# A change to a kernel

A Trainium2 kernel in raw Bass. Each change is traced through the code before it is run; then its result is given, and at the end why.

## The inputs

From the reference program:

~~~python
D_MODEL = 1024
BATCH = 1
SEQ = 1024
DEPTH = 1
DEC_BATCH = 8
DEC_SEQ = 16
PAST_LEN = 1024
CHUNK = 64
GMLP_CHUNK = 128
GMLP_WIDTH = D_MODEL // 2
GMLP_HEADS = 4
GMLP_HEAD_DIM = GMLP_WIDTH // GMLP_HEADS
SSM_WIDTH = D_MODEL - GMLP_WIDTH
SSM_GROUP = 16
SSM_GROUPS = SSM_WIDTH // SSM_GROUP
SSM_STATE = 64
MIX_WIDTH = GMLP_WIDTH + SSM_WIDTH
IN_WIDTH = 2 * GMLP_WIDTH + SSM_WIDTH
N_EXPERTS = 16
N_EXPERT_GROUPS = 4
EXPERTS_PER_GROUP = N_EXPERTS // N_EXPERT_GROUPS
TOP_K = 2
D_EXPERT = D_MODEL // 2
EPS = 1e-6
DT_MIN = 1e-3
DT_MAX = 1e-1
kernel_name = 'hybrid_gmlp_s5_moe_stream_step'
F32 = jnp.float32
~~~

The reference program's inputs, by name, type and shape:

~~~text
x_prompt: float32 [1, 1024, 1024]
x_sample: float32 [8, 16, 1024]
c_prompt: float32 [1, 1024]
c_sample: float32 [8, 1024]
state_s5_re: float32 [1, 8, 32, 64]
state_s5_im: float32 [1, 8, 32, 64]
w_ada: float32 [1, 1024, 6144]
b_ada: float32 [1, 6144]
g_norm_mix: float32 [1, 1024]
g_norm_ffn: float32 [1, 1024]
w_in: float32 [1, 1024, 1536]
gmlp_v_gain: float32 [1, 512]
gmlp_w_spatial: float32 [1, 4, 128, 128]
gmlp_b_spatial: float32 [1, 4, 128]
s5_a_re: float32 [1, 32, 64]
s5_a_im: float32 [1, 32, 64]
s5_log_dt: float32 [1, 32]
s5_b_re: float32 [1, 32, 64, 16]
s5_b_im: float32 [1, 32, 64, 16]
s5_c_re: float32 [1, 32, 16, 64]
s5_c_im: float32 [1, 32, 16, 64]
s5_d: float32 [1, 32, 16]
s5_w_glu: float32 [1, 512, 512]
s5_b_glu: float32 [1, 512]
w_out: float32 [1, 1024, 1024]
w_router: float32 [1024, 16]
b_router: float32 [16]
w_gate: float32 [1, 16, 1024, 512]
w_up: float32 [1, 16, 1024, 512]
w_down: float32 [1, 16, 512, 1024]
g_final: float32 [1024]
~~~

## The kernel

This version passes the check below. Parts that the changes do not touch are left out, as marked.

~~~python
import math
from contextlib import ExitStack
import concourse.bass as bass
from concourse import mybir
ALU = mybir.AluOpType
ACT = mybir.ActivationFunctionType
AX = mybir.AxisListType
# ... lines 8 to 13 stand in the diff
SEQ, DB, DS = 1024, 8, 16
NT = (SEQ + DB * DS) // P
TP = SEQ // P
TOK = NT * P
NC = 1 + DB
GW = D // 2
# ... lines 20 to 26 left out
SB = 2
NE, NG, EG = 16, 4, 4
DE = D // 2
KE = DE // P
BN = 192
HB = BN // 2
CAP = TOK
ROUNDS = CAP // BN
# ... lines 35 to 40 stand in the diff
TWO_PI_MID = 0.0019340515136718750
TWO_PI_LO = 2 * math.pi - TWO_PI_HI - TWO_PI_MID
assert CAP % BN == 0 and L * SQ == P
def hybrid_step(nc, x_prompt, x_sample, c_prompt, c_sample, state_re, state_im, w_ada, b_ada, g_mix, g_ffn,
                w_in, v_gain, w_sp, b_sp, a_re, a_im, log_dt, b_re, b_im, c_re, c_im, d_skip, w_glu, b_glu,
                w_out, w_router, b_router, w_gate, w_up, w_down, g_final,
                y_prompt, y_sample, sp_re, sp_im, ss_re, ss_im, v_new):
    ctx = ExitStack()
    with ctx:
        def sb(name, shape, dt=F32):
            return ctx.enter_context(nc.sbuf_tensor(name, shape, dt))
        def sem(name):
            return ctx.enter_context(nc.semaphore(name))
        ctx.enter_context(nc.allow_non_contiguous_dma(reason="small parameter tables"))
        ub_d = nc.dram_tensor("ub_scratch", (GW, L, CH), F32).ap()
        y_d = nc.dram_tensor("y_scratch", (GW, L, CH), F32).ap()
        h2_d = nc.dram_tensor("h2_scratch", (TOK, D), F32).ap()
# ... lines 58 to 63 stand in the diff
        for name, n in sizes.items():
            off[name] = at
            at += n
        def area(region, start, *shape, parts=P):
            n = math.prod(shape)
            a = off[region] + start
            flat = arena[0:parts, a:a + n]
            if len(shape) == 1:
                return flat
            names = ["i", "j", "k", "l"][:len(shape)]
            return flat.rearrange("p (" + " ".join(names) + ") -> p " + " ".join(names),
                                  **dict(zip(names[1:], shape[1:])))
        ring = area("RW", 0, 3, KD, 512)
        hT = area("RA", 0, KD, TOK)
        H = area("RA", 0, 2, PR, CH)
        Y = area("RA", 4608, SG, CH)
        dtmp = area("RC", 0, SG, SQ)
        uT = area("RB", 0, KG, TOK)
        vn = area("RC", 0, NT, GW)
        bT = area("RC", 0, KG, TOK)
        ubT = area("RD", 0, 2, L, CH)
        U = area("RE", 0, SG, CH)
        yT = area("RE", 0, KG, L * CH)
# ... lines 87 to 93 stand in the diff
        crow = area("RB", 768, 4, P)
        wsrow = area("RB", 1280, GH, P)
# ... lines 96 to 102 stand in the diff
        cc = area("RT", 2048, 2, PR, SQ)
        arows = area("RD", 1024, 512, parts=NC)
        EH = area("RT", 512, 2, PR, SS)
        wS = area("RT", 0, GH, P)
        bnat = area("RB", 1792, 2, PR, SQ)
        wtmp = area("RC", 0, 2, PR, L + 1, SQ)[:, 0]
        wtmp2 = area("RC", 2304, PR, L + 1, SQ)
        KT = area("RE", 0, SG, P, parts=SQ)
        gnat = area("RT", 0, 2, SB, L, SQ)
        gt = area("RT", 512, 2, SB, P)
        tm = area("RT", 1024, 6, SB, P)
        bc = area("RG", 0, 6, D)
        gfb = area("RD", 0, 2, D)
        h2r = area("RA", 0, 2, D)
        h2T = area("RA", 2048, 2, KD, P)
        wtm = area("RA", 4096, 2, 512)
        ytm = area("RD", 0, 2, 288)
# ... lines 120 to 133 stand in the diff
        rt = area("RC", 0, 16, NT * NE)
        ident = sb("ident", [P, P])
        tri = sb("tri", [P, P], BF16)
        ones = sb("ones", [P, P], BF16)
        modT = sb("modT", [P, 48, NC])
        Am = sb("Am", [P, KD, NC])
        Af = sb("Af", [P, KD, NC])
        vecT = sb("vecT", [P, 68])
        cT = sb("cT", [P, NC, KD])
# ... lines 143 to 152 left out
        st = sb("st", [P, 6, NT])
        bn6 = sb("bn6", [P, 2, 6])
        wr = sb("wr", [P, KD, NE])
        brt = sb("brt", [P, NE])
        mv = sb("mv", [P, NT, 2])
        small = area("RC", 2304, 20, NT)
        ohb = sb("ohb", [P, NT, NE], BF16)
        ebase = sb("ebase", [P, NE])
        iot = sb("iot", [1, EXTRA])
        etab = sb("etab", [1, NE])
        lst = sb("lst", [P, 2, NT], I32)
# ... lines 164 to 184 stand in the diff
            def link(ins):
                count[0] += 1
# ... lines 187 to 191 left out
        ORDER = [("ada", c) for c in range(4)] + [("in", 2), ("in", 1), ("in", 0)] \
# ... lines 193 to 202 left out
        def x_tile(t):
            return x_rows[t] if t < TP else xs_rows
        def c_rows(eng, r, c_in):
            for h in range(2):
                for gg in range(8):
                    src = c_in[0, 16 * h + 2 * gg:16 * h + 2 * gg + 2].rearrange("a q p -> q a p")
                    eng.dma_start(crow[16 * gg:16 * gg + 16, 2 * r + h].rearrange("q (a p) -> q a p", a=2), src).then_inc(S["ld_c"], 16)
        @block.sync
        def _(sp):
            sp.dma_start(rows[0:8, 0], c_prompt.rearrange("a (k p) -> (a k) p", p=P)).then_inc(S["ld_vec"], 16)
            sp.dma_start(rows[8:72, 0], c_sample.rearrange("a (k p) -> (a k) p", p=P)).then_inc(S["ld_vec"], 16)
            sp.dma_start(rows[0:48, 1], b_ada.rearrange("a (k p) -> (a k) p", p=P)).then_inc(S["ld_vec"], 16)
# ... lines 215 to 243 stand in the diff
                sp.dma_start(dst, fin[:, t % 2]).then_inc(S[f"y_done{t % 2}"], 16)
            sp.wait_ge(S["y_done0"], 16 * 5)
            sp.wait_ge(S["y_done1"], 16 * 4)
            sp.wait_ge(S["fs_out"], 64)
            sp.wait_ge(S["v_out"], 16)
        @block.gpsimd
        def _(gp):
# ... lines 251 to 260 left out
            gp.dma_start(arow[0:PR, 0], a_re[0].rearrange("(g a) p -> g (a p)", a=2)).then_inc(S["ld_s5"], 16)
            gp.dma_start(arow[0:PR, 1], a_im[0].rearrange("(g a) p -> g (a p)", a=2)).then_inc(S["ld_s5"], 16)
            for r, (s_in, b_in) in enumerate(((state_re, b_re), (state_im, b_im))):
                gp.dma_start(srow[:, r], s_in[0].rearrange("b (g a) p -> (b g) (a p)", a=2)).then_inc(S["ld_s5"], 16)
                gp.dma_start(bnat[:, r], b_in[0].rearrange("(g a) p q -> (a p) g q", a=2)).then_inc(S["ld_s5"], 16)
            for a in range(2):
                gp.dma_start(q[SS * a:SS * a + SS, 0], log_dt[0].rearrange("(g a) -> a g", a=2)[a].partition_broadcast(SS)).then_inc(S["ld_s5"], 16)
            gp.dma_start(dq[:, :], d_skip[0].rearrange("g q -> q g")).then_inc(S["ldq"], 16)
# ... lines 269 to 277 stand in the diff
            gp.dma_start(list_d.rearrange("(p n) a -> p (n a)", p=P), zi).then_inc(S["list_zero"], 16)
            gp.wait_ge(S["w_table"], 1)
            for s in range(PR // SB):
                sl = slice(SB * s, SB * s + SB)
                if s == 0:
                    gp.wait_ge(S["xt_ps"], NT)
# ... lines 284 to 288 left out
                for r in range(2):
# ... lines 290 to 292 left out
                    b1 = bb[:, 1 - r, sl].unsqueeze(2).to_broadcast([P, SB, L, SQ])
# ... lines 294 to 296 left out
                    last = g.tensor_tensor(gnat[:, r], t0, t1, ALU.subtract if r == 0 else ALU.add)
                    if r == 0:
                        lk(last)
                    else:
                        last.then_inc(S["g_nat"], 1)
# ... lines 302 to 307 stand in the diff
                for k in range(2):
                    gp.indirect_dma_start(out=list_d, out_offset=bass.IndirectOffsetOnAxis(ap=lst[:, k, t:t + 1], axis=0),
                                          in_=tokid[:, t:t + 1], in_offset=None).then_inc(S["scat"], 16)
            gp.wait_ge(S["scat"], 16 * 2 * NT)
            gp.wait_ge(S["h2_out0"], 16 * 5)
            gp.wait_ge(S["h2_out1"], 16 * 4)
# ... lines 314 to 320 stand in the diff
                gp.sem_inc(S["idx_seen"], 1)
                for h in range(2):
# ... lines 323 to 331 stand in the diff
                    gp.wait_ge(S["comb_used"], t - 1)
                for k in range(2):
                    gp.indirect_dma_start(out=YA[:, t % 2, k], out_offset=None, in_=ys_d,
                                          in_offset=bass.IndirectOffsetOnAxis(ap=lst[:, k, t:t + 1], axis=0)).then_inc(S[f"comb_in{t % 2}"], 16)
        @block.scalar
        def _(act):
            a = nc.scalar
            lk = chained(act, S["chain_s"])
            act.dma_start(wsrow, w_sp[0].rearrange("h i j -> i h j")).then_inc(S["ld_mlp"], 16)
# ... lines 341 to 348 stand in the diff
                    act.wait_ge(S["ada_ps"], c)
                a.copy(arows, B[c % 2][0:NC, :]).then_inc(S["ada_rows"], 1)
# ... lines 351 to 356 stand in the diff
            a.copy(aT[:, :, :], B[1][:, 0:32].rearrange("p (r g) -> p r g", r=2)).then_inc(S["cond_t"], 1)
            a.copy(h0[:, :, :, :], B[1][:, 128:384].rearrange("p (r b g) -> p r b g", r=2, b=DB)).then_inc(S["cond_t"], 1)
            a.copy(cc, B[2][:, :].rearrange("p (r g q) -> p r g q", r=2, g=PR)).then_inc(S["cond_t"], 1)
            act.wait_ge(S["ld_s5"], 16 * 8)
# ... lines 361 to 364 left out
            a.activation(q[:, 5], q[:, 2], ACT.Exp, scale=float(L)).then_inc(S["dt_in"], 1)
            act.wait_ge(S["ang_in"], 1)
            a.activation(q[:, 8], q[:, 6], ACT.Sin).then_inc(S["cs_in"], 1)
            a.activation(q[:, 9], q[:, 7], ACT.Sin).then_inc(S["cs_in"], 1)
            for c in range(1, 4):
# ... lines 370 to 377 stand in the diff
                if t + 1 < NT:
# ... lines 379 to 392 stand in the diff
                if tb == 0 and j >= 2:
                    act.wait_ge(S[f"ub_out{j % 2}"], 16 * (j // 2))
                a.copy(ubT[:, j % 2, :, 48 * tb:48 * tb + 48],
# ... lines 396 to 413 left out
            act.dma_start(vgain, v_gain[0].partition_broadcast(P)).then_inc(S["ld_gain"], 16)
            act.dma_start(bsp, b_sp[0].partition_broadcast(P)).then_inc(S["ld_gain"], 16)
# ... lines 416 to 419 left out
            a.activation(st[:, 2], st[:, 3], ACT.Sqrt, bias=eps[:, 0:1]).then_inc(S["std_v"], 1)
# ... lines 421 to 427 left out
            for r in range(2):
                a.copy(H[:, r, :, 0:SS], EH[:, r]).then_inc(S["e_out"], 1)
            act.wait_ge(S["e_out"], 3)
            for s in range(PR // SB):
# ... lines 432 to 434 left out
                a.copy(gt, B[2 + s % 2][:, :].rearrange("p (r g m) -> p r g m", r=2, g=SB)).then_inc(S["g_sb"], 1)
                modulation_rows(4 + s)
            act.wait_ge(S["ws_zero"], 1)
            act.wait_ge(S["ws_done"], 2)
            for b in range(DB):
                act.dma_start(wS[DS * b:DS * b + DS, :, DS * b:DS * b + DS], wT[0:DS, :, 0:DS]).then_inc(S["wdiag"], 16)
# ... lines 441 to 453 left out
            a.copy(fsr, B[2][:, :].rearrange("p (r m) -> p r m", r=4)).then_inc(S["fs_sb"], 1)
# ... lines 455 to 458 left out
            act.wait_ge(S["v_done"], 1)
            act.dma_start(v_new[0].rearrange("b s d -> (b s) d"), vn[:, NT - 1]).then_inc(S["v_out"], 16)
            act.wait_ge(S["mix_ps"], NT)
            act.wait_ge(S["mod_all"], 1)
            def widen(dst, src, first):
                a.copy(dst.rearrange("p (k b s) -> p k b s", k=KD, b=DB),
                       src[:, first:first + KD, 1:NC].unsqueeze(3).to_broadcast([P, KD, DB, DS])).then_inc(S["wide_in"], 1)
# ... lines 466 to 479 left out
            act.dma_start(X1[:, 0:TP], x_prompt[0].rearrange("(t p) d -> p t d", p=P)).then_inc(S["ld_xres"], 16)
            act.dma_start(X1[:, TP], xs_rows).then_inc(S["ld_xres"], 16)
# ... lines 482 to 496 left out
            for t in range(NT):
                act.wait_ge(S["x1_done"], t + 1)
                lk(a.activation(junk_h, X1[:, t], ACT.Square, accum_out=st[:, 0, t:t + 1]))
                a.activation(st[:, 1, t:t + 1], st[:, 0, t:t + 1], ACT.Sqrt, scale=1.0 / D, bias=eps[:, 0:1]).then_inc(S["ss_done"], 1)
                if t:
                    h2_columns(t - 1)
            h2_columns(NT - 1)
# ... lines 504 to 529 stand in the diff
                a.activation(st[:, 1, t:t + 1], st[:, 0, t:t + 1], ACT.Sqrt, scale=1.0 / D, bias=eps[:, 0:1]).then_inc(S["fin_rs"], 1)
        @block.tensor
        def _(pe):
            T = nc.tensor
            pe.wait_ge(S["consts"], 1)
            pe.wait_ge(S["ld_vec"], 16 * 6)
            T.transpose(B[0][:, 0:68], rows[0:68, 1], ident[0:68, 0:68])
            T.transpose(B[0][:, 128:200], rows[0:72, 0], ident[0:72, 0:72]).then_inc(S["cols_t"], 1)
            pe.wait_ge(S["ld_mlp"], 16 * 3)
# ... lines 539 to 541 left out
            def modulation(c):
                w = arrived(pe, ("ada", c))
                if c >= 2:
                    pe.wait_ge(S["ada_sb"], c - 1)
                for k in range(KD):
                    last = T.matmul(B[c % 2][0:NC, :], cT[:, :, k], w[:, k], start=(k == 0), stop=(k == KD - 1))
                last.then_inc(S["ring_used"], 1)
# ... lines 549 to 553 left out
            def turned(x, t, banks):
                for k in range(KD):
                    last = T.transpose(B[banks + k // 4][:, P * (k % 4):P * (k % 4) + P], x[:, P * k:P * k + P], ident[:, :])
                return last
            pe.wait_ge(S["cond_done"], 2)
            modulation(0)
            pe.wait_ge(S["ld_s5"], 16 * 8)
            pe.wait_ge(S["ld_c"], 16 * 32)
# ... lines 562 to 572 left out
            pe.wait_ge(S["ada_sb"], 4)
            pe.wait_ge(S["ws_done"], 1)
            for t in range(NT):
                pe.wait_ge(S["x_norm"], t + 1)
# ... lines 577 to 583 stand in the diff
            for n in range(12):
                j, tb = divmod(n, 3)
                if n >= 4:
                    pe.wait_ge(S["ub_sb"], n - 3)
                for k in range(KD):
                    last = T.matmul(B[4 + n % 4][:, 0:384], w[:, k, P * j:P * j + P], hT[:, k, 384 * tb:384 * tb + 384],
                                    start=(k == 0), stop=(k == KD - 1))
                last.then_inc(S["ub_ps"], 1)
            pe.wait_ge(S["ub_ps"], 12)
            pe.sem_inc(S["ring_used"], 1)
# ... lines 594 to 613 left out
            pe.sem_inc(S["ring_used"], 1)
# ... lines 615 to 625 left out
            pe.sem_inc(S["ring_used"], 1)
# ... lines 627 to 638 left out
            for s in range(PR // SB):
# ... lines 640 to 642 left out
                for r in range(2):
                    for i in range(SB):
                        for lo in (0, SS):
                            last = T.matmul(B[4 + 2 * (s % 2) + r][lo:lo + SS, CH * i:CH * i + CH], gt[:, r, i, lo:lo + SS],
# ... lines 647 to 649 left out
                    g_turned(s + 1)
                modulation(4 + s)
# ... lines 652 to 662 stand in the diff
                    last = T.matmul(B[t % 2][:, P * h:P * h + P], vn[:, t, P * h:P * h + P], (wT if t < TP else wS)[:, h],
                                    start=True, stop=True)
                last.then_inc(S["mix_ps"], 1)
# ... lines 666 to 671 stand in the diff
                    pe.wait_ge(S["y_sb"], n - 1)
                o = B[4 + 2 * (n % 2) + g % 2][:, CH * (gp % 3):CH * (gp % 3) + CH]
                T.matmul(o, MT[:, g], U[:, g], start=True, stop=False)
                for r in range(2):
# ... lines 676 to 681 stand in the diff
            for r in range(2):
                last = T.transpose(B[2][0:PR, P * (2 + r):P * (2 + r) + P], fs[:, r, 0], ident[:, :])
# ... lines 684 to 686 left out
            def spread(n, src, first, own):
                if n >= 2:
                    pe.wait_ge(S["bc_sb"], n - 1)
                if n % 2:
                    pe.wait_ge(S["wide_in"], n // 2 + 1)
# ... lines 692 to 711 left out
            pe.sem_inc(S["ring_used"], 1)
# ... lines 713 to 718 left out
            def h2_turn(t):
# ... lines 720 to 722 left out
                turned(h2r[:, t % 2], t, 0).then_inc(S["h2t_ps"], 1)
# ... lines 724 to 742 left out
            pe.sem_inc(S["ring_used"], 1)
            pe.sem_inc(S["ring_used"], 1)
# ... lines 745 to 750 left out
            T.matmul(B[3][:, 0:NT * NE], tri[:, :], oh, start=True, stop=False)
            for d in range(1, NT):
                T.matmul(B[3][:, NE * d:NT * NE], ones[:, :], oh[:, 0:(NT - d) * NE], start=False, stop=(d == NT - 1))
            for t in range(NT):
                last = T.matmul(B[2][:, 256:256 + NE], ones[:, :], oh[:, NE * t:NE * t + NE], start=(t == 0), stop=(t == NT - 1))
# ... lines 756 to 761 stand in the diff
                    for k in range(KD):
                        last = T.transpose(B[4 + 2 * h + k // 4][:, HB * (k % 4):HB * (k % 4) + HB], XR[:, h, P * k:P * k + P],
                                           ident[0:HB, 0:HB])
                    last.then_inc(S["xt2_ps"], 1)
# ... lines 766 to 799 stand in the diff
            lk = chained(dve, S["chain_v"])
            def tt(o, a, b, op):
                return v.tensor_tensor(o, a, b, op)
            dve.wait_ge(S["ws_done"], 1)
            v.memset(wT[64:P, :, 0:64], 0.0).then_inc(S["ws_done"], 1)
# ... lines 805 to 829 left out
            def modulation(c):
                dve.wait_ge(S["ada_ps"], c + 1)
                tt(modT[:, 4 * c:4 * c + 4], B[c % 2][:, 0:4 * NC].rearrange("p (j c) -> p j c", j=4),
                   vecT[:, 4 * c:4 * c + 4].unsqueeze(2).to_broadcast([P, 4, NC]), ALU.add).then_inc(S["ada_sb"], 1)
            for c in range(4):
                modulation(c)
            dve.wait_ge(S["ada_sb"], 4)
            v.scalar_tensor_tensor(out=Am[:, :, :], in0=modT[:, 8:16], scalar=1.0,
                                   in1=vecT[:, 48:56].unsqueeze(2).to_broadcast([P, KD, NC]),
                                   op0=ALU.add, op1=ALU.mult).then_inc(S["am_done"], 1)
# ... lines 840 to 846 stand in the diff
                    x_normalised(t + 1)
                dve.wait_ge(S["xt_ps"], t + 1)
# ... lines 849 to 853 left out
                else:
                    for k in range(KD):
                        src = B[2 * (t % 2) + k // 4][:, P * (k % 4):P * (k % 4) + P].rearrange("p (b s) -> p b s", b=DB)
# ... lines 857 to 916 left out
            v.scalar_tensor_tensor(out=W[:, 1], in0=wtmp, scalar=-1.0, in1=wtmp2, op0=ALU.mult,
                                   op1=ALU.subtract).then_inc(S["w_table"], 1)
# ... lines 919 to 923 left out
            for t in range(NT):
# ... lines 925 to 927 left out
                v.tensor_copy(st[:, 3, t:t + 1], mv[:, t, 1:2]).then_inc(S["stats_v"], 1)
            dve.wait_ge(S["std_v"], 1)
            dve.wait_ge(S["ld_gain"], 32)
# ... lines 931 to 934 left out
            last.then_inc(S["v_done"], 1)
# ... lines 936 to 939 left out
            while n < P:
                u = tuple(q[:, 11 + r].unsqueeze(2).to_broadcast([P, PR, n]) for r in range(2))
                if n == SS:
                    dve.sem_inc(S["e_done"], 1)
# ... lines 944 to 953 left out
            dve.sem_inc(S["e_out"], 1)
            dve.wait_ge(S["e_out"], 3)
            for s in range(PR // SB):
                sl = slice(SB * s, SB * s + SB)
# ... lines 958 to 984 left out
            dve.wait_ge(S["ada_sb"], 12)
# ... lines 986 to 1003 left out
            last.then_inc(S["h_done"], 1)
            for t in range(NT):
                dve.wait_ge(S["mix_ps"], t + 1)
                if t:
                    dve.wait_ge(S["mix_sb"], t)
                src = B[t % 2][:, :]
# ... lines 1010 to 1023 left out
            dve.wait_ge(S["ld_xres"], 32)
            dve.wait_ge(S["bc_sb"], 6)
            dve.wait_ge(S["y_out"], 16 * L)
            for t in range(NT):
                c = 0 if t < TP else 1
                for h in range(2):
                    n = 2 * t + h
                    sl = slice(512 * h, 512 * h + 512)
                    dve.wait_ge(S["wo_ps"], n + 1)
                    tt(wtm[:, h], B[4 + n % 4][:, :], bc[:, 4 + c, sl], ALU.mult).then_inc(S["wo_used"], 1)
# ... lines 1034 to 1056 left out
            tt(r3[0], r3[0], spread(col(0)), ALU.subtract).then_inc(S["e_in"], 1)
# ... lines 1058 to 1093 left out
            nb, cum, shift = rt[:, 10, 0:NE], rt[:, 11, 0:NE], rt[:, 12, 0:NE]
# ... lines 1095 to 1109 left out
            for k in range(2):
                lk(tt(rt[:, 8], rt[:, 6 + k], rt[:, 9], ALU.mult))
                lk(v.tensor_reduce(col(5), r3[8], AX.X, ALU.add))
# ... lines 1113 to 1116 left out
            big = rt[0:1, 13:15].rearrange("p a b -> p (a b)")[:, 0:EXTRA * NE].rearrange("p (x e) -> p x e", e=NE)
            lk(tt(big, cum[0:1].unsqueeze(1).to_broadcast([1, EXTRA, NE]), iot[:, :].unsqueeze(2).to_broadcast([1, EXTRA, NE]), ALU.is_le))
            lk(v.tensor_copy(b64[:, 0:NE], etab[:, :]))
            lk(v.tensor_reduce(b64[:, NE:MAXB], big, AX.X, ALU.add))
# ... lines 1121 to 1143 stand in the diff
                dve.wait_ge(S[f"comb_in{t % 2}"], 32 * (t // 2) + 32)
                y0, y1 = YA[:, t % 2, 0], YA[:, t % 2, 1]
# ... lines 1146 to 1150 left out
                dve.sem_inc(S["comb_used"], 1)
# ... lines 1152 to 1173 left out
    for i, shape in enumerate(_OUTS):
# ... lines 1175 to 1178 left out
~~~

## The check

Each version is built for the chip and then run in the instruction-level simulator with its race detector on. The run must end, and the outputs must be finite and agree with the reference within bounds. A version can fail by a data race, a semaphore race, a deadlock, NaN or inf, wrong values, a read of memory that it has not written, or a refusal by the build. The simulator fills memory that was never written with NaN and refuses most reads of bytes that still belong to an earlier tile. The race detector takes semaphore waits and drains, with what follows from them, as order. Queue order serves between TensorE's matmuls and transposes, except in the row-tile case below; on another engine it does not order a compute instruction's write after an earlier compute instruction's read, whatever the distance. It also counts as data races, when nothing orders them, two engines on one PSUM bank and 32-partition quadrant, reads included; two matmuls from different row tiles of one tiling mode into one bank and quadrant; and two Pool instructions in which different Q7 cores both read or both write the same 16 partitions, the cores being counted from each operand's start partition. A wait on an engine's compute instruction covers its earlier compute instructions. Most reads of SBUF or PSUM bytes last written under another tensor's name are refused, padding included.

## Change 1, to the kernel above

~~~diff
--- before.py
+++ after.py
@@ -8,6 +8,7 @@
 F32 = mybir.dt.float32
 I32 = mybir.dt.int32
 BF16 = mybir.dt.bfloat16
+F32R = mybir.dt.float32r
 P = 128
 D = 1024
 KD = D // P
@@ -35,6 +36,7 @@
 EXTRA = 2 * TOK // (BN + 1)
 MAXB = NE + EXTRA
 LROWS = (MAXB + 1) * BN
+SLOTS, SLW = 2 * KE + KE, D
 EPS = 1e-6
 PI = math.pi
 TWO_PI_HI = 6.28125
@@ -58,6 +60,7 @@
         list_d = nc.dram_tensor("list_scratch", (LROWS, 1), I32).ap()
         ys_d = nc.dram_tensor("expert_rows", (MAXB * BN, D), F32).ap()
         sizes = dict(RA=9216, RB=4608, RC=4608, RD=2304, RE=4608, RF=4608, RG=4096, RT=2560, RW=12288)
+        arena_at = -(-nc.sbuf_base // 32) * 32
         arena = sb("arena", [P, sum(sizes.values())])
         off = {}
         at = 0
@@ -87,7 +90,7 @@
         W = area("RF", 0, 2, PR, L + 1, SQ)
         X1 = area("RE", 0, NT, D)
         MT = area("RG", 0, SG, P)
-        xin = area("RT", 0, 2, D)
+        xin = [area("RT", 0, D), area("RT", D, D), area("RC", 0, D), area("RC", D, D)]
         rows = area("RB", 0, 2, P)
         arow = area("RB", 256, 2, P)
         srow = area("RB", 512, 2, P)
@@ -96,7 +99,7 @@
         junk_x = area("RB", 2304, 512).bitcast(BF16)
         junk_h = area("RA", 5120, 512).bitcast(BF16)
         zi = area("RB", 2816, LROWS // P).bitcast(I32)
-        zf = area("RD", 1536, 512)
+        zf = area("RT", 2048, 512)
         vgain = area("RD", 1536, GW)
         bsp = area("RD", 512, GH, P)
         smp = area("RT", 1024, 6, PR, DB)
@@ -120,14 +123,22 @@
         gtm = area("RD", 0, 2, SB, L * SQ).rearrange("p i s (l q) -> p i s l q", l=L)
         mtm = area("RD", 1024, GH, P)
         fsr = area("RD", 1536, 4, P)
-        wg = area("RW", 0, KD, DE)
-        wu = area("RW", 4096, KD, DE)
-        wd = area("RW", 8192, KE, D)
         XR = area("RB", 0, 2, D, parts=HB)
         OUT = area("RB", 2048, 2, D, parts=HB)
-        xT = area("RA", 0, KD, BN)
-        heT = area("RA", 1536, KE, BN)
-        sil = area("RA", 2304, 2, BN)
+        gate = area("RC", 3072, 2, BN)
+        up = area("RC", 3072 + 2 * BN, 2, BN)
+        sil = area("RC", 3072 + 4 * BN, 2, BN)
+        he = area("RC", 3072 + 6 * BN, 2, BN)
+        def rounded(name, region, start, *shape, dt=F32R):
+            return nc.alloc_sbuf_tensor_at(name, [P, *shape], dt, offset=arena_at + 4 * (off[region] + start))
+        w_raw = [rounded(f"w_raw{n}", "RW", n * SLW, SLW, dt=F32)[:, :] for n in range(SLOTS)]
+        w_lo = [rounded(f"w_lo{n}", "RW", n * SLW, SLW)[:, :] for n in range(SLOTS)]
+        w_hi = [rounded(f"w_hi{n}", "RA", n * SLW, SLW)[:, :] if n < 9 else rounded(f"w_hi{n}", "RG", D + (n - 9) * SLW, SLW)[:, :]
+                for n in range(SLOTS)]
+        x_hl = rounded("x_hl", "RC", 0, KD, 2, BN)
+        he_hl = rounded("he_hl", "RT", 0, 2, KE, HB + P)
+        SLICE_ORDER = [("gate", 0), ("up", 0), ("gate", 1), ("up", 1), ("gate", 2), ("up", 2), ("gate", 3), ("up", 3)] \
+            + [("down", f) for f in range(KE)]
         YA = area("RW", 0, 2, 2, D)
         fin = area("RW", 4096, 2, D)
         gfin = area("RG", 0, D)
@@ -164,21 +175,22 @@
         tokid = sb("tokid", [P, NT], I32)
         gates = sb("gates", [P, 2, NT])
         tab = sb("tab", [1, 32], I32)
-        nblk = sb("nblk", [1, 1], I32)
+        nblk = sb("nblk", [1, 2], I32)
         idx = sb("idx", [HB, 2], I32)
         eps = sb("eps", [P, 1])
         b64 = area("RC", 2560, 32, parts=1)
         B = [ctx.enter_context(nc.psum_tensor(f"bank{i}", [P, 512], F32)) for i in range(8)]
-        names = ("ys_zero idx_seen wide_in ws_zero ld_gain ld_vec ld_s5 ld_c ld_mlp ld_x0 ld_x1 ld_w0 ld_w1 ld_w2 ld_xres ld_gates "
+        names = ("ys_zero idx_seen wide_in ws_zero ld_gain ld_vec ld_s5 ld_c ld_mlp ld_x0 ld_x1 ld_x2 ld_x3 ld_w0 ld_w1 ld_w2 ld_xres ld_gates "
                  "consts zeroed cols_t cond_t s5_t ws_t cond_done cT_done w_table kt_ps kt_sb kt_done mt_placed "
                  "ada_rows ada_ps ada_sb am_done sq_done x_rs x_norm x_used xt_ps ht_sb_v ht_sb_s ring_used ub_ps ub_sb ub_out0 ub_out1 u_in "
                  "v_ps v_gelu v_done v_out uu_ps u_sb e_done g_nat g_ps g_sb v5_ps v5_used h_done ws_done "
                  "mix_ps mix_sb y_ps y_sb y_out y_in glu_ps sig_sb b_done bc_ps bc_sb wo_ps wo_used x1_done ss_done rs_done "
                  "h2_rows h2_out0 h2_out1 h2t_ps h2t_sb lg_ps exp_done e_in oh_done pre_ps pos_done list_zero scat tab_done "
-                 "idx_in rows_in xt2_ps xt2_sb gate_ps up_ps silu_done he_done gu_free wd_free ld_gu ld_wd down_ps out_sb out_d rows_free "
+                 "idx_in rows_in xt2_ps xt2_sb gate_done up_done he_full silu_done he_done w_used hi_done lo_done xh_done down_ps out_sb out_d rows_free "
                  "comb_in0 comb_in1 comb_used fin_ss fin_rs fin_done y_done0 y_done1 fs_t fs_sb fs_out chain_v chain_s chain_g chain_p smp wdiag "
                  "x_scale e_out dt_in mg_in ang_in cs_in stats_v std_v ldq mod_all").split()
         S = {n: sem(n) for n in names}
+        LDS = [sem(f"ld_slice{n}") for n in range(SLOTS)]
         block = ctx.enter_context(nc.Block())
         def chained(eng, s):
             count = [0]
@@ -215,29 +227,33 @@
             sp.dma_start(rows[48:56, 1], g_mix.rearrange("a (k p) -> (a k) p", p=P)).then_inc(S["ld_vec"], 16)
             sp.dma_start(rows[56:64, 1], g_ffn.rearrange("a (k p) -> (a k) p", p=P)).then_inc(S["ld_vec"], 16)
             sp.dma_start(rows[64:68, 1], b_glu.rearrange("a (k p) -> (a k) p", p=P)).then_inc(S["ld_vec"], 16)
-            c_rows(sp, 1, c_im)
             for n in range(3):
                 kind, c = ORDER[n]
                 sp.dma_start(ring[:, n], cols(WSRC[kind], c)).then_inc(LDW[n], 16)
+                if n == 1:
+                    c_rows(sp, 1, c_im)
             for n in range(3, len(ORDER)):
                 kind, c = ORDER[n]
                 sp.wait_ge(S["ring_used"], n - 2)
                 dst = ring[:, n % 3, 0:4] if kind == "glu" else ring[:, n % 3]
                 sp.dma_start(dst, cols(WSRC[kind], c)).then_inc(LDW[n % 3], 16)
-            for i in range(1):
-                sp.wait_ge(S["ring_used"], len(ORDER))
-                sp.dma_start(wg, w_gate[0, 0].rearrange("(k p) n -> p k n", p=P)).then_inc(S["ld_gu"], 16)
-                sp.dma_start(wu, w_up[0, 0].rearrange("(k p) n -> p k n", p=P)).then_inc(S["ld_gu"], 16)
-                sp.dma_start(wd, w_down[0, 0].rearrange("(k p) n -> p k n", p=P)).then_inc(S["ld_wd"], 16)
+            def slices(e, used):
+                for n, (kind, f) in enumerate(SLICE_ORDER):
+                    if used is not None:
+                        sp.wait_ge(S["w_used"], used + n + 1)
+                    if kind == "down":
+                        sp.dma_start(w_raw[n], w_down[0, e].rearrange("a (f p) n -> p (a f) n", p=P)[:, f]).then_inc(LDS[n], 16)
+                    else:
+                        w = w_gate if kind == "gate" else w_up
+                        src = w[0, e].rearrange("a (k p) n -> p (a k) n", p=P)[:, :, P * f:P * f + P]
+                        sp.dma_start(w_raw[n].rearrange("p (k n) -> p k n", k=KD), src).then_inc(LDS[n], 16)
+            sp.wait_ge(S["ring_used"], len(ORDER))
+            slices(slice(0, 1), None)
             sp.wait_ge(S["tab_done"], 1)
             n_blocks = sp.value_load(nblk[0:1, 0:1], min_val=NE, max_val=NE + EXTRA)
             with sp.Fori(1, n_blocks) as i:
                 e = sp.value_load(tab[0:1, bass.ds(i, 1)], min_val=0, max_val=NE - 1)
-                sp.wait_ge(S["gu_free"], i)
-                sp.dma_start(wg, w_gate[0, bass.ds(e, 1)].rearrange("a (k p) n -> p (a k) n", p=P)).then_inc(S["ld_gu"], 16)
-                sp.dma_start(wu, w_up[0, bass.ds(e, 1)].rearrange("a (k p) n -> p (a k) n", p=P)).then_inc(S["ld_gu"], 16)
-                sp.wait_ge(S["wd_free"], i)
-                sp.dma_start(wd, w_down[0, bass.ds(e, 1)].rearrange("a (k p) n -> p (a k) n", p=P)).then_inc(S["ld_wd"], 16)
+                slices(bass.ds(e, 1), SLOTS * (i - 1))
             for t in range(NT):
                 sp.wait_ge(S["fin_done"], t + 1)
                 dst = y_prompt[0].rearrange("(t p) d -> t p d", p=P)[t] if t < TP else y_sample.rearrange("b s d -> (b s) d")
@@ -269,9 +285,6 @@
             g.memset(MT, 0.0).then_inc(S["zeroed"], 1)
             lk(g.memset(zi, 0))
             g.iota(tokid[:, :], pattern=[[P, NT]], base=0, channel_multiplier=1).then_inc(S["zeroed"], 1)
-            lk(g.memset(zf, 0.0))
-            gp.dma_start(ys_d[NE * BN:MAXB * BN].rearrange("(p a) (b n) -> p (a b) n", p=64, n=512),
-                         zf[0:64].unsqueeze(1).to_broadcast([64, EXTRA * BN // 64 * 2, 512])).then_inc(S["ys_zero"], 16)
             g.iota(ebase[:, :], pattern=[[BN, NE]], base=0, channel_multiplier=0, allow_small_or_imprecise_dtypes=True).then_inc(S["zeroed"], 1)
             g.iota(iot[:, :], pattern=[[1, EXTRA]], base=0, channel_multiplier=0, allow_small_or_imprecise_dtypes=True).then_inc(S["zeroed"], 1)
             g.iota(etab[:, :], pattern=[[1, NE]], base=0, channel_multiplier=0, allow_small_or_imprecise_dtypes=True).then_inc(S["zeroed"], 1)
@@ -302,6 +315,11 @@
                         gp.wait_ge(S["g_nat"], s + 1)
             gp.wait_ge(S["g_ps"], PR // SB)
             g.memset(wS, 0.0).then_inc(S["ws_zero"], 1)
+            gp.wait_ge(S["mix_ps"], NT)
+            gp.wait_ge(S["h_done"], 1)
+            lk(g.memset(zf, 0.0))
+            gp.dma_start(ys_d[NE * BN:MAXB * BN].rearrange("(p a) (b n) -> p (a b) n", p=64, n=512),
+                         zf[0:64].unsqueeze(1).to_broadcast([64, EXTRA * BN // 64 * 2, 512])).then_inc(S["ys_zero"], 16)
             gp.wait_ge(S["list_zero"], 16)
             gp.wait_ge(S["pos_done"], 1)
             for t in range(NT):
@@ -314,7 +332,7 @@
             gp.wait_ge(S["tab_done"], 1)
             n_blocks = gp.value_load(nblk[0:1, 0:1], min_val=NE, max_val=NE + EXTRA)
             gp.sem_inc(S["rows_free"], 1)
-            with gp.Fori(0, n_blocks + 1) as i:
+            with gp.Fori(0, n_blocks) as i:
                 gp.wait_ge(S["rows_free"], i + 1)
                 gp.dma_start(idx[:, :], list_d[bass.ds(i * BN, BN)].rearrange("(h p) a -> p (h a)", p=HB)).then_inc(S["idx_in"], 16)
                 gp.wait_ge(S["idx_in"], 16 * i + 16)
@@ -323,9 +341,10 @@
                     gp.indirect_dma_start(out=XR[:, h], out_offset=None, in_=h2_d,
                                           in_offset=bass.IndirectOffsetOnAxis(ap=idx[:, h:h + 1], axis=0)).then_inc(S["rows_in"], 16)
                 gp.wait_ge(S["rows_in"], 32 * i + 32)
+            gp.wait_ge(S["ys_zero"], 16)
             gp.wait_ge(S["out_d"], 32 * n_blocks + 16)
             gp.sem_inc(S["idx_seen"], 1)
-            gp.wait_ge(S["wd_free"], n_blocks)
+            gp.wait_ge(S["w_used"], SLOTS * n_blocks)
             gp.sem_inc(S["idx_seen"], 1)
             for t in range(NT):
                 if t >= 2:
@@ -341,8 +360,6 @@
             act.dma_start(wr[:, :, :], w_router.rearrange("(k p) n -> p k n", p=P)).then_inc(S["ld_mlp"], 16)
             act.dma_start(brt[:, :], b_router.partition_broadcast(P)).then_inc(S["ld_mlp"], 16)
             c_rows(act, 0, c_re)
-            for t in range(2):
-                act.dma_start(xin[:, t], x_tile(t)).then_inc(S[f"ld_x{t}"], 16)
             def modulation_rows(c):
                 act.wait_ge(S["ring_used"], place["ada", c] + 1)
                 if c:
@@ -351,6 +368,8 @@
             act.wait_ge(S["cols_t"], 1)
             a.activation(cT[:, :, :], B[0][:, 128:200].rearrange("p (j k) -> p j k", k=KD), ACT.Silu).then_inc(S["cond_done"], 1)
             a.copy(vecT[:, :], B[0][:, 0:68]).then_inc(S["cond_done"], 1)
+            for t in range(4):
+                act.dma_start(xin[t], x_tile(t)).then_inc(S[f"ld_x{t}"], 16)
             act.wait_ge(S["ws_t"], 1)
             a.copy(wT[:, :, :], B[3][:, :].rearrange("p (h i) -> p h i", h=GH)).then_inc(S["ws_done"], 1)
             act.wait_ge(S["s5_t"], 1)
@@ -370,8 +389,8 @@
                 modulation_rows(c)
             act.wait_ge(S["consts"], 3)
             def x_sumsq(t):
-                act.wait_ge(S[f"ld_x{t % 2}"], 16 * (t // 2 + 1))
-                lk(a.activation(junk_x, xin[:, t % 2], ACT.Square, accum_out=st[:, 0, t:t + 1]))
+                act.wait_ge(S[f"ld_x{t % 4}"], 16 * (t // 4 + 1))
+                lk(a.activation(junk_x, xin[t % 4], ACT.Square, accum_out=st[:, 0, t:t + 1]))
                 a.activation(st[:, 1, t:t + 1], st[:, 0, t:t + 1], ACT.Sqrt, scale=1.0 / D, bias=eps[:, 0:1]).then_inc(S["sq_done"], 1)
             x_sumsq(0)
             for t in range(NT):
@@ -379,14 +398,13 @@
                     x_sumsq(t + 1)
                 act.wait_ge(S["am_done"], 1)
                 act.wait_ge(S["xt_ps"], t + 1)
-                if t + 2 < NT:
-                    act.dma_start(xin[:, t % 2], x_tile(t + 2)).then_inc(S[f"ld_x{t % 2}"], 16)
+                if t + 4 < NT:
+                    act.dma_start(xin[t % 4], x_tile(t + 4)).then_inc(S[f"ld_x{t % 4}"], 16)
                 if t < TP:
                     for k in range(4, KD):
                         last = a.activation(hT[:, k, P * t:P * t + P], B[2 * (t % 2) + k // 4][:, P * (k % 4):P * (k % 4) + P],
                                             ACT.Identity, scale=Am[:, k, 0:1], bias=modT[:, k, 0:1])
                     last.then_inc(S["ht_sb_s"], 1)
-            act.wait_ge(S["ys_zero"], 16)
             for n in range(12):
                 j, tb = divmod(n, 3)
                 act.wait_ge(S["ub_ps"], n + 1)
@@ -504,26 +522,45 @@
             act.dma_start(gfin, g_final.partition_broadcast(P)).then_inc(S["ld_gates"], 16)
             act.wait_ge(S["e_in"], 1)
             a.activation(rt[:, 1], rt[:, 0], ACT.Exp).then_inc(S["exp_done"], 1)
+            def high_parts(i, *slots):
+                for n in slots:
+                    act.wait_ge(LDS[n], 16 * i + 16)
+                    a.copy(w_hi[n], w_raw[n]).then_inc(S["hi_done"], 1)
+            act.wait_ge(S["h2_out0"], 16 * 5)
+            act.wait_ge(S["h2_out1"], 16 * 4)
+            high_parts(0, *range(8))
             act.wait_ge(S["tab_done"], 1)
             n_blocks = act.value_load(nblk[0:1, 0:1], min_val=NE, max_val=NE + EXTRA)
-            def rows_to_columns(i):
-                for h in range(2):
-                    act.wait_ge(S["xt2_ps"], 2 * i + h + 1)
-                    for m in range(2):
-                        last = a.copy(xT[:, 4 * m:4 * m + 4, HB * h:HB * h + HB],
-                                      B[4 + 2 * h + m][:, 0:4 * HB].rearrange("p (k n) -> p k n", k=4))
-                    last.then_inc(S["xt2_sb"], 1)
-            rows_to_columns(0)
-            with act.Fori(0, n_blocks) as i:
+            last_block = act.value_load(nblk[0:1, 1:2], min_val=NE - 1, max_val=NE + EXTRA - 1)
+            def rows_to_columns(i, h):
+                act.wait_ge(S["xt2_ps"], 2 * i + h + 1)
+                for m in range(2):
+                    last = a.copy(x_hl[:, 4 * m:4 * m + 4, 0, HB * h:HB * h + HB],
+                                  B[4 + 2 * h + m][:, 0:4 * HB].rearrange("p (k n) -> p k n", k=4))
+                last.then_inc(S["xh_done"], 1)
+            def block_on_act(i, more):
                 for f in range(KE):
-                    act.wait_ge(S["gate_ps"], KE * i + f + 1)
-                    if f >= 2:
-                        act.wait_ge(S["he_done"], KE * i + f)
-                    a.activation(sil[:, f % 2], B[f % 2][:, 0:BN], ACT.Silu).then_inc(S["silu_done"], 1)
-                rows_to_columns(i + 1)
+                    here = (i, 8 + 2 * f) if f < 2 else (i + 1, 2 * f - 4)
+                    split = f < 2 or more
+                    if split:
+                        high_parts(here[0], here[1])
+                    act.wait_ge(S["gate_done"], KE * i + f + 1)
+                    a.activation(sil[:, f % 2], gate[:, f % 2], ACT.Silu).then_inc(S["silu_done"], 1)
+                    if split:
+                        high_parts(here[0], here[1] + 1)
+                if more:
+                    rows_to_columns(i + 1, 0)
+                    high_parts(i + 1, 4)
+                    rows_to_columns(i + 1, 1)
+                    high_parts(i + 1, 5, 6, 7)
                 for h in range(2):
                     act.wait_ge(S["out_sb"], 2 * i + h + 2)
                     act.dma_start(ys_d[bass.ds(i * BN + HB * h, HB)], OUT[:, h]).then_inc(S["out_d"], 16)
+            for h in range(2):
+                rows_to_columns(0, h)
+            with act.Fori(0, last_block) as i:
+                block_on_act(i, True)
+            block_on_act(last_block, False)
             for t in range(NT):
                 act.wait_ge(S["fin_ss"], t + 1)
                 lk(a.activation(junk_h, X1[:, t], ACT.Square, accum_out=st[:, 0, t:t + 1]))
@@ -577,7 +614,7 @@
                 if t >= 2:
                     pe.wait_ge(S["ht_sb_v"], t - 1)
                     pe.wait_ge(S["ht_sb_s"], t - 1)
-                turned(xin[:, t % 2], t, 2 * (t % 2)).then_inc(S["xt_ps"], 1)
+                turned(xin[t % 4], t, 2 * (t % 2)).then_inc(S["xt_ps"], 1)
             pe.wait_ge(S["ht_sb_v"], NT)
             pe.wait_ge(S["ht_sb_s"], TP)
             w = arrived(pe, ("in", 2))
@@ -652,11 +689,7 @@
                 if s:
                     modulation_turned(3 + s)
             modulation_turned(11)
-            pe.wait_ge(S["v_done"], 1)
-            pe.wait_ge(S["ws_done"], 2)
-            pe.wait_ge(S["wdiag"], 16 * DB)
-            pe.wait_ge(S["ada_sb"], 12)
-            for t in range(NT):
+            def mix(t):
                 if t >= 2:
                     pe.wait_ge(S["mix_sb"], t - 1)
                 for h in range(GH):
@@ -666,6 +699,9 @@
             pe.wait_ge(S["v5_used"], PR // SB)
             pe.wait_ge(S["mt_placed"], 16 * L)
             pe.wait_ge(S["h_done"], 1)
+            pe.wait_ge(S["v_done"], 1)
+            pe.wait_ge(S["ws_done"], 2)
+            pe.wait_ge(S["ada_sb"], 12)
             for g in range(SG):
                 n, gp, lo = g // 6, g // 2, SS * (g % 2)
                 if g % 6 == 0 and n >= 2:
@@ -676,6 +712,10 @@
                     last = T.matmul(o, W[lo:lo + SS, r, gp, 1:L + 1, :], H[lo:lo + SS, r, gp], start=False, stop=(r == 1))
                 if g % 6 == 5 or g == SG - 1:
                     last.then_inc(S["y_ps"], 1)
+                    mix(n)
+            pe.wait_ge(S["wdiag"], 16 * DB)
+            for t in range(6, NT):
+                mix(t)
             pe.wait_ge(S["g_sb"], PR // SB)
             for r in range(2):
                 T.transpose(B[2][:, P * r:P * r + P], fs[:, r, 1:NC].rearrange("p b g -> p (b g)"), ident[:, :])
@@ -756,6 +796,7 @@
             last.then_inc(S["pre_ps"], 1)
             pe.wait_ge(S["tab_done"], 1)
             n_blocks = pe.value_load(nblk[0:1, 0:1], min_val=NE, max_val=NE + EXTRA)
+            last_block = pe.value_load(nblk[0:1, 1:2], min_val=NE - 1, max_val=NE + EXTRA - 1)
             def turn_rows(i):
                 pe.wait_ge(S["rows_in"], 32 * i + 32)
                 for h in range(2):
@@ -766,34 +807,44 @@
             turn_rows(0)
             pe.wait_ge(S["xt2_ps"], 2)
             pe.sem_inc(S["rows_free"], 1)
-            with pe.Fori(0, n_blocks) as i:
-                pe.wait_ge(S["ld_gu"], 32 * i + 32)
+            def products(o, w_h, w_l, k, first, last):
+                T.matmul(o[:, 0:2 * BN], w_h, x_hl[:, k].rearrange("p r n -> p (r n)"), start=first, stop=False)
+                return T.matmul(o[:, 0:BN], w_l, x_hl[:, k, 0], start=False, stop=last)
+            def block_on_pe(i, more):
                 pe.wait_ge(S["xt2_sb"], 2 * i + 2)
                 for f in range(KE):
-                    pe.wait_ge(S["he_done"], KE * i + (f if f >= 2 else 1))
-                    for k in range(KD):
-                        last = T.matmul(B[f % 2][:, 0:BN], wg[:, k, P * f:P * f + P], xT[:, k], start=(k == 0), stop=(k == KD - 1))
-                    last.then_inc(S["gate_ps"], 1)
-                    for k in range(KD):
-                        last = T.matmul(B[2 + f % 2][:, 0:BN], wu[:, k, P * f:P * f + P], xT[:, k], start=(k == 0), stop=(k == KD - 1))
-                    last.then_inc(S["up_ps"], 1)
-                pe.wait_ge(S["up_ps"], KE * i + KE)
-                pe.sem_inc(S["gu_free"], 1)
+                    for m, (bank, name) in enumerate(((f % 2, "gate_ps"), (2 + f % 2, "up_ps"))):
+                        n = 2 * f + m
+                        pe.wait_ge(S["lo_done"], SLOTS * i + n + 1)
+                        if m == 0:
+                            pe.wait_ge(S["he_done"], KE * i + (f if f >= 2 else 1))
+                        for k in range(KD):
+                            last = products(B[bank], w_hi[n][:, P * k:P * k + P], w_lo[n][:, P * k:P * k + P], k, k == 0, k == KD - 1)
+                        last.then_inc(S["w_used"], 1)
                 pe.wait_ge(S["out_sb"], 2 * i + 1)
-                turn_rows(i + 1)
-                pe.wait_ge(S["xt2_ps"], 2 * i + 4)
-                pe.sem_inc(S["rows_free"], 1)
-                pe.wait_ge(S["ld_wd"], 16 * i + 16)
-                pe.wait_ge(S["he_done"], KE * i + KE + 1)
-                for h in range(2):
-                    pe.wait_ge(S["xt2_sb"], 2 * i + 3 + h)
-                    for n in range(2):
-                        for f in range(KE):
-                            last = T.matmul(B[4 + 2 * h + n][0:HB, :], heT[:, f, HB * h:HB * h + HB], wd[:, f, 512 * n:512 * n + 512],
-                                            start=(f == 0), stop=(f == KE - 1))
-                        last.then_inc(S["down_ps"], 1)
-                pe.wait_ge(S["down_ps"], 4 * i + 4)
-                pe.sem_inc(S["wd_free"], 1)
+                if more:
+                    turn_rows(i + 1)
+                    pe.wait_ge(S["xt2_ps"], 2 * i + 4)
+                    pe.sem_inc(S["rows_free"], 1)
+                for f in range(KE):
+                    pe.wait_ge(S["lo_done"], SLOTS * i + 8 + f + 1)
+                    pe.wait_ge(S["he_done"], KE * i + f + 2)
+                    for h in range(2):
+                        if f == 0 and more:
+                            pe.wait_ge(S["xt2_sb"], 2 * i + 3 + h)
+                        rows_h, rows_l = (he_hl[:, r, f, HB * h:HB * h + P] for r in range(2))
+                        for n in range(2):
+                            o = B[4 + 2 * h + n][:, :]
+                            w_h, w_l = w_hi[8 + f][:, 512 * n:512 * n + 512], w_lo[8 + f][:, 512 * n:512 * n + 512]
+                            T.matmul(o, rows_h, w_h, start=(f == 0), stop=False)
+                            T.matmul(o, rows_h, w_l, start=False, stop=False)
+                            last = T.matmul(o, rows_l, w_h, start=False, stop=(f == KE - 1))
+                            if f == KE - 1 and not (h == 1 and n == 1):
+                                last.then_inc(S["down_ps"], 1)
+                    last.then_inc(S["w_used"], 1)
+            with pe.Fori(0, last_block) as i:
+                block_on_pe(i, True)
+            block_on_pe(last_block, False)
         @block.vector
         def _(dve):
             v = nc.vector
@@ -840,7 +891,7 @@
             def x_normalised(t):
                 dve.wait_ge(S["sq_done"], t + 1)
                 lk(v.reciprocal(st[:, 4, t:t + 1], st[:, 1, t:t + 1]))
-                v.tensor_scalar(xin[:, t % 2], xin[:, t % 2], st[:, 4, t:t + 1], None, ALU.mult).then_inc(S["x_norm"], 1)
+                v.tensor_scalar(xin[t % 4], xin[t % 4], st[:, 4, t:t + 1], None, ALU.mult).then_inc(S["x_norm"], 1)
             x_normalised(0)
             for t in range(NT):
                 if t + 1 < NT:
@@ -1121,23 +1172,67 @@
             lk(v.tensor_scalar(b64[:, NE:MAXB], b64[:, NE:MAXB], NE - 1.0, None, ALU.min))
             lk(v.tensor_copy(tab[:, 0:MAXB], b64[:, 0:MAXB]))
             lk(v.tensor_scalar(shift[0:1, 0:1], cum[0:1, NE - 1:NE], float(NE), None, ALU.add))
-            v.tensor_copy(nblk[:, :], shift[0:1, 0:1]).then_inc(S["tab_done"], 1)
+            lk(v.tensor_scalar(shift[0:1, 1:2], cum[0:1, NE - 1:NE], float(NE - 1), None, ALU.add))
+            v.tensor_copy(nblk[:, :], shift[0:1, 0:2]).then_inc(S["tab_done"], 1)
             dve.wait_ge(S["tab_done"], 1)
             n_blocks = dve.value_load(nblk[0:1, 0:1], min_val=NE, max_val=NE + EXTRA)
+            last_block = dve.value_load(nblk[0:1, 1:2], min_val=NE - 1, max_val=NE + EXTRA - 1)
             dve.sem_inc(S["he_done"], 1)
             dve.sem_inc(S["out_sb"], 1)
             dve.sem_inc(S["out_d"], 16)
-            with dve.Fori(0, n_blocks) as i:
+            def low_parts(i, *slots):
+                for n in slots:
+                    dve.wait_ge(S["hi_done"], SLOTS * i + n + 1)
+                    tt(w_lo[n], w_raw[n], w_hi[n], ALU.subtract).then_inc(S["lo_done"], 1)
+            def both_halves(o, bank):
+                return v.tensor_reduce(o, bank[:, 0:2 * BN].rearrange("p (r n) -> p n r", r=2), AX.X, ALU.add)
+            def columns_low(i, h):
+                dve.wait_ge(S["xh_done"], 2 * i + h + 1)
+                for m in range(2):
+                    sl = slice(HB * h, HB * h + HB)
+                    last = tt(x_hl[:, 4 * m:4 * m + 4, 1, sl], B[4 + 2 * h + m][:, 0:4 * HB].rearrange("p (k n) -> p k n", k=4),
+                              x_hl[:, 4 * m:4 * m + 4, 0, sl], ALU.subtract)
+                last.then_inc(S["xt2_sb"], 1)
+            def block_on_dve(i, more):
                 for f in range(KE):
+                    here = (i, 8 + 2 * f) if f < 2 else (i + 1, 2 * f - 4)
+                    split = f < 2 or more
+                    dve.wait_ge(S["w_used"], SLOTS * i + 2 * f + 1)
+                    both_halves(gate[:, f % 2], B[f % 2]).then_inc(S["gate_done"], 1)
+                    if split:
+                        low_parts(*here)
+                    dve.wait_ge(S["w_used"], SLOTS * i + 2 * f + 2)
+                    both_halves(up[:, f % 2], B[2 + f % 2]).then_inc(S["up_done"], 1)
+                    dve.wait_ge(S["up_done"], KE * i + f + 1)
                     dve.wait_ge(S["silu_done"], KE * i + f + 1)
-                    dve.wait_ge(S["up_ps"], KE * i + f + 1)
-                    tt(heT[:, f], sil[:, f % 2], B[2 + f % 2][:, 0:BN], ALU.mult).then_inc(S["he_done"], 1)
+                    tt(he[:, f % 2], sil[:, f % 2], up[:, f % 2], ALU.mult).then_inc(S["he_full"], 1)
+                    tt(he_hl[:, 0, f, 0:BN], sil[:, f % 2], up[:, f % 2], ALU.mult).then_inc(S["he_full"], 1)
+                    dve.wait_ge(S["he_full"], 2 * (KE * i + f) + 2)
+                    tt(he_hl[:, 1, f, 0:BN], he[:, f % 2], he_hl[:, 0, f, 0:BN], ALU.subtract).then_inc(S["he_done"], 1)
+                    if split:
+                        low_parts(here[0], here[1] + 1)
+                if more:
+                    columns_low(i + 1, 0)
+                    low_parts(i + 1, 4)
+                    columns_low(i + 1, 1)
+                    low_parts(i + 1, 5, 6, 7)
                 dve.wait_ge(S["out_d"], 32 * i + 16)
                 for h in range(2):
                     for n in range(2):
-                        dve.wait_ge(S["down_ps"], 4 * i + 2 * h + n + 1)
+                        if h == 1 and n == 1:
+                            dve.wait_ge(S["w_used"], SLOTS * i + SLOTS)
+                        else:
+                            dve.wait_ge(S["down_ps"], 3 * i + 2 * h + n + 1)
                         last = v.tensor_copy(OUT[:, h, 512 * n:512 * n + 512], B[4 + 2 * h + n][0:HB, :])
                     last.then_inc(S["out_sb"], 1)
+            for r in range(2):
+                lk(v.tensor_scalar(he_hl[:, r, :, BN:], ident[:, 0:P - HB].unsqueeze(1).to_broadcast([P, KE, P - HB]), 0.0, None, ALU.mult))
+            low_parts(0, *range(8))
+            for h in range(2):
+                columns_low(0, h)
+            with dve.Fori(0, last_block) as i:
+                block_on_dve(i, True)
+            block_on_dve(last_block, False)
             dve.wait_ge(S["ld_gates"], 16)
             for t in range(NT):
                 c = 0 if t < TP else 1
~~~

### Trace

1. Hunks, in order.
 - F32R, `SLOTS` = 12, `SLW` = 1024, `arena_at`.
 - `xin` becomes four tiles: RT 0..2048 and RC 0..2048. `zf` moves from RD to RT 2048..2560.
 - The expert buffers become `w_raw`/`w_lo` (RW), `w_hi` (RA, RG), `x_hl` (RC), `he_hl` (RT), and `gate`, `up`, `sil`, `he` (RC 3072 on).
 - `nblk` has two entries; there are new semaphores and twelve `LDS`.
 - SP: the `c_im` rows load later and weights load by slice.
 - Pool: the zero fill of `ys_d` moves after `mix_ps`/`h_done`, the loop loses a trip, and `ys_zero` is awaited after it.
 - ACT: `xin` loads move, the `ys_zero` wait is removed, and high parts are added.
 - PE: `mix(t)` is interleaved with the y groups; experts use split products.
 - DVE: low parts, half sums, two-part `he`.

2. Do the spaces fit? `x_hl` is 8·2·192 = 3072 words; `gate`, `up`, `sil`, `he` take 384 each, ending at 4608, exactly RC. Nine `w_hi` slots fill RA (9216); three take RG 1024..4096, clear of `gfin`. `he_hl` is 2·4·224 = 1792 of 2560. RW is 12·1024 = 12288. All fit.

3. Is aliasing by name safe? DMA writes `w_raw[n]`, ACT reads it under that name, DVE reads it and writes `w_lo[n]` over the same elements, and PE reads `w_lo[n]`. Each reader sees its own name. For h=1 the stationary operand reads `he_hl` columns 96..223; 192..223 come from the `he_hl[:, r, :, BN:]` zeroing, and `he_done` follows it on DVE. `XR`, `OUT`, `YA`, `fin` stay arena names from write to read.

4. Can `w_hi` overwrite live RA data? `high_parts(0, *range(8))` follows waits on `e_in`, `h2_out0` = 80 and `h2_out1` = 64. The waits cover the stored rows; `e_in` appears only after logits on DVE.

5. Slice counts. ACT splits 0..7 of block 0, then inside block i slots 8,9,10,11, then 0,1 (f=2), 2,3 (f=3), 4..7 of i+1. So `hi_done` is always 12i+n+1, and `lo_done` follows the same order. In block 0, PE's slot 8 waits for `lo_done` 9, supplied by DVE at f=0. Slot 0 of block 1 is loaded after `w_used` 1, before ACT needs it at f=2 of block 0. A middle trip, i=5: loading slot 0 of block 6 needs `w_used` 61, PE's first slice of block 5. The peeled last trip has `more` false on ACT, PE and DVE, so slots 8..11 are split and nothing further. No cycle.

6. Bank checks. Gate banks 0,1 and up banks 2,3: PE at f≥2 waits for `he_done` 4i+f; the initial 1 makes that `he` of f-2, after both reductions. Banks 4..7: ACT copies, `xh_done`, DVE subtracts, `xt2_sb` 2i+3+h, then PE's down products. `down_ps` has three increments per block; the fourth result uses `w_used` 12i+12. All agree.

7. Same-engine reuse on DVE. `up[0]` is rewritten at f=2 after the `he_full` wait of f=0. `he[0]` was read by the subtract that raised `he_done`; PE's f=2 waits for it and DVE then waits for `w_used` 12i+5. `sil` is rewritten after `gate_done`, which covers DVE's earlier read. These hold.

8. Does row fetching end cleanly? Pool now runs n_blocks trips. `rows_free` gets 1, then 1 after `turn_rows(0)`, then one per trip of `last_block`, so block n_blocks-1 is fetched and transposed. Good.

9. Do the front moves hold? `xin[t % 4]` reloads for t=0..4 after `xt_ps` t+1; `ld_x0` reaches 48 for t=8. Whether `dtmp` or other RC writes lie inside this interval is in left-out DVE lines. `mix(0..5)` follow y groups ending at g=5, 11, 17, 23, 29, 31; `wS` is first read at t=8, after the `wdiag` wait. No printed wait on Pool's later work stands before it, so Pool's `mix_ps` wait closes no visible cycle.

10. Is `zf` safe at RT 2048? Older `cc` and `tm` users precede `h_done` and `mix_ps` = 9. Later `bc` ends at RT 2048 and `he_hl` at 1792. The source bytes are safe.

11. Its destination: the fill writes `ys_d[NE * BN:MAXB * BN]`, rows 3072..5183. ACT stores `ys_d[bass.ds(i * BN + HB * h, HB)]`; for i=16, h=0 that is rows 3072..3167, the same DRAM bytes. Formerly ACT ran `act.wait_ge(S["ys_zero"], 16)` before the `ub` copies, ordering every store. Now the only printed wait is Pool's, after its Fori. What ties block 16's store to the fill? The store waits for `out_sb`, which goes back through PE, `rows_in` and the row gathers. Pool issues those gathers without having awaited `ys_zero`.

12. Does sharing Pool's queue with the gathers close it? The Trainium skill's DMA page says two DMAs through one engine or queue are not ordered and names the completion semaphore as the ordering available. So `rows_in` does not show that the fill has landed. The final Pool wait protects only the combining gathers.

13. Does block 16 run? `n_blocks` is NE plus the overflow count, up to 16+11. The mean load is 2304/16 = 144 against 192 per block; one expert more than a third above the mean gives an extra block. Router weights are not printed, but shared modulation shifts for 1024 prompt tokens make such skew plausible.

14. Weighing: the expert pipeline's counts, banks and names close. The remaining fault is the unordered pair of DRAM writes, fill against stores of blocks 16 and above. It depends on an overflowing expert and on the detector giving no credit to queue order among DMAs. A data race is forecast, with real room for a pass.

Verdict before the run: it fails with a data race (chance of passing: 42 in 100).

### Result

The version passed the check.

## Why change 1 passed

A near version was refused by the build:

~~~text
AssertionError: tensor_tensor: in0 and in1 cannot both be in PSUM; an instruction reads at most one non-scalar input from PSUM (copy one to SBUF first)
  line 848, in hybrid_step: @block.vector
  line 1230, in _: block_on_dve(i, True)
  line 1197, in block_on_dve: tt(gate[:, f % 2], B[f % 2][:, 0:BN], B[f % 2][:, BN:2 * BN], ALU.add).then_inc(S["gate_done"], 1)
  line 853, in tt: return v.tensor_tensor(o, a, b, op)
~~~

From that version to this one (the hunks that bear on the fault; 13 others are left out):

~~~diff
--- before.py
+++ after.py
@@ -1182,5 +1184,7 @@
                 for n in slots:
                     dve.wait_ge(S["hi_done"], SLOTS * i + n + 1)
-                    tt(w_lo[:, n], wraw[:, n], hi(n), ALU.subtract).then_inc(S["lo_done"], 1)
+                    tt(w_lo[n], w_raw[n], w_hi[n], ALU.subtract).then_inc(S["lo_done"], 1)
+            def both_halves(o, bank):
+                return v.tensor_reduce(o, bank[:, 0:2 * BN].rearrange("p (r n) -> p n r", r=2), AX.X, ALU.add)
             def columns_low(i, h):
                 dve.wait_ge(S["xh_done"], 2 * i + h + 1)
@@ -1195,9 +1199,9 @@
                     split = f < 2 or more
                     dve.wait_ge(S["w_used"], SLOTS * i + 2 * f + 1)
-                    tt(gate[:, f % 2], B[f % 2][:, 0:BN], B[f % 2][:, BN:2 * BN], ALU.add).then_inc(S["gate_done"], 1)
+                    both_halves(gate[:, f % 2], B[f % 2]).then_inc(S["gate_done"], 1)
                     if split:
                         low_parts(*here)
                     dve.wait_ge(S["w_used"], SLOTS * i + 2 * f + 2)
-                    tt(up[:, f % 2], B[2 + f % 2][:, 0:BN], B[2 + f % 2][:, BN:2 * BN], ALU.add).then_inc(S["up_done"], 1)
+                    both_halves(up[:, f % 2], B[2 + f % 2]).then_inc(S["up_done"], 1)
                     dve.wait_ge(S["up_done"], KE * i + f + 1)
                     dve.wait_ge(S["silu_done"], KE * i + f + 1)
~~~

The place that could most easily have broken is the halving sum. `products` leaves two halves in one bank, `o[:, 0:2 * BN]`, which must be added. The near version ran `tt(gate[:, f % 2], B[f % 2][:, 0:BN], B[f % 2][:, BN:2 * BN], ALU.add)`, and the build refused it: in0 and in1 both in PSUM. The message states the rule, at most one non-scalar PSUM input per instruction. The Trainium skill's PSUM page agrees for VectorE and adds that a second one reads as zeros on the chip with no error.

This version calls `both_halves`, a `tensor_reduce` with one PSUM input, viewed as `p (r n) -> p n r`, so X sums the two halves for each column. `columns_low` keeps one PSUM and one SBUF input; `tt(he[:, f % 2], sil[:, f % 2], up[:, f % 2], ALU.mult)` reads SBUF only.

The `ys_d` fill against stores of blocks 16 and above was not reported. Likely it is ordered through `gp.wait_ge(S["scat"], 16 * 2 * NT)`, whose DMAs Pool issues after the fill, or no overflow block ran; the result does not say which.

The trace in hindsight. Step 12 went wrong. It took "two DMAs are not ordered" and concluded that later completions show nothing about the fill. The DMA page also says a semaphore increment is a strongly ordered write that lands after every earlier write of that SDMA engine, and that on SWDGE all 16 engines post one. Pool issues the fill, then the scatters, and waits `gp.wait_ge(S["scat"], 16 * 2 * NT)`, the full 288, before any row gather. By that page the fill has landed by then; whether the detector credits it is not shown. Step 11 was right that no printed wait on `ys_zero` precedes the stores; the passing version keeps that. Step 13 made an overflow block plausible, without a router weight to show it.

No step checked the operands of the new `both_halves` or `columns_low`, although PSUM operand legality was the near version's fault. The counts in steps 5, 6 and 8 recount correctly.

To carry over. When a change adds VectorE arithmetic on PSUM halves, count the PSUM tensor inputs of each instruction. When a wait on a Pool DMA is moved later, check whether a full wait on a later SWDGE DMA already covers it.
